# A change to a kernel

A Trainium2 kernel in raw Bass. Each change is traced through the code before it is run; then its result is given, and at the end why.

## The inputs

From the reference program:

~~~python
D_MODEL = 1024
BATCH = 1
SEQ = 1024
DEPTH = 1
D_MIX = D_MODEL
RWKV_HEAD = 64
RWKV_HEADS = 8
RWKV_WIDTH = RWKV_HEADS * RWKV_HEAD
DECAY_LORA = 64
ICLR_LORA = 64
GATE_LORA = 128
MLA_HEADS = 8
MLA_NOPE = 64
MLA_ROPE = 32
MLA_V = 64
MLA_WIDTH = MLA_HEADS * MLA_V
Q_LORA = 384
KV_LORA = 256
ROPE_BASE = 10000.0
ATTN_BLOCK = 128
D_FF = 4 * D_MODEL
ALPHA = (2 * DEPTH) ** 0.25
BETA = (8 * DEPTH) ** -0.25
LN_EPS = 1e-5
RMS_EPS = 1e-6
GN_EPS = 64e-5
RWKV_SPLITS = [RWKV_WIDTH, RWKV_WIDTH, RWKV_WIDTH, DECAY_LORA, ICLR_LORA, GATE_LORA]
MLA_SPLITS = [Q_LORA, KV_LORA, MLA_ROPE]
RWKV_COLS = sum(RWKV_SPLITS)
MLA_COLS = sum(MLA_SPLITS)
IN_COLS = RWKV_COLS + MLA_COLS
kernel_name = "hymba_rwkv7_mla_deepnorm_layer"
_drawn_inputs = setup_inputs
def setup_inputs(seed: int = 0) -> dict:
    key = jax.random.key(seed)
    ks = jax.random.split(key, 26)
    f32 = jnp.float32
    nrm = lambda k, shape, s: jax.random.normal(k, shape, f32) * s
    L = DEPTH
    x = jax.random.normal(ks[0], (BATCH, SEQ, D_MODEL), f32)
    offset = jax.random.randint(ks[1], (BATCH, 1), 0, 4096, dtype=jnp.int32)
    positions = (offset + jnp.arange(SEQ, dtype=jnp.int32)[None, :]).astype(jnp.int32)
    return {
        "x": x,
        "positions": positions,
        "w_in": nrm(ks[2], (L, D_MODEL, IN_COLS), D_MODEL ** -0.5),
        "shift_mu": jax.random.uniform(ks[3], (L, RWKV_COLS), f32),
        "decay_w0": jax.random.uniform(ks[4], (L, RWKV_WIDTH), f32, -5.0, 1.0),
        "decay_w2": nrm(ks[5], (L, DECAY_LORA, RWKV_WIDTH), 0.1),
        "iclr_a0": nrm(ks[6], (L, RWKV_WIDTH), 0.5),
        "iclr_a2": nrm(ks[7], (L, ICLR_LORA, RWKV_WIDTH), 0.1),
        "gate_g2": nrm(ks[8], (L, GATE_LORA, RWKV_WIDTH), GATE_LORA ** -0.5),
        "k_k": 0.85 + nrm(ks[9], (L, RWKV_WIDTH), 0.05),
        "k_a": 1.0 + nrm(ks[10], (L, RWKV_WIDTH), 0.05),
        "r_k": nrm(ks[11], (L, RWKV_HEADS, RWKV_HEAD), 0.1),
        "lnx_g": 1.0 + nrm(ks[12], (L, RWKV_WIDTH), 0.1),
        "lnx_b": nrm(ks[13], (L, RWKV_WIDTH), 0.01),
        "q_norm_g": 1.0 + nrm(ks[14], (L, Q_LORA), 0.1),
        "w_uq": nrm(ks[15], (L, Q_LORA, MLA_HEADS * (MLA_NOPE + MLA_ROPE)), Q_LORA ** -0.5),
        "kv_norm_g": 1.0 + nrm(ks[16], (L, KV_LORA), 0.1),
        "w_ukv": nrm(ks[17], (L, KV_LORA, MLA_HEADS * (MLA_NOPE + MLA_V)), KV_LORA ** -0.5),
        "w_out": nrm(ks[18], (L, D_MIX, D_MODEL), BETA * D_MIX ** -0.5),
        "ln1_g": 1.0 + nrm(ks[19], (L, D_MODEL), 0.1),
        "ln1_b": nrm(ks[20], (L, D_MODEL), 0.01),
        "w_ffn1": nrm(ks[21], (L, D_MODEL, D_FF), D_MODEL ** -0.5),
        "w_ffn2": nrm(ks[22], (L, D_FF, D_MODEL), BETA * D_FF ** -0.5),
        "ln2_g": 1.0 + nrm(ks[23], (L, D_MODEL), 0.1),
        "ln2_b": nrm(ks[24], (L, D_MODEL), 0.01),
    }
def setup_inputs(seed=0):
    import zlib
    import numpy as np
    out = dict(_drawn_inputs(seed))
    spreads = {}
    factors = {'decay_w2': 5.632,
     'k_k': 61.592,
     'k_a': 17.667,
     'lnx_g': 8.275,
     'lnx_b': 64.0,
     'q_norm_g': 8.0,
     'kv_norm_g': 7.917,
     'ln1_b': 5.671,
     'ln2_b': 5.711}
    for name, (base, spread) in spreads.items():
        noise = np.random.default_rng([zlib.crc32(name.encode()), seed]).standard_normal(out[name].shape)
        drawn = base * np.exp(spread * noise) if base else spread * noise
        out[name] = __import__('jax').numpy.asarray(drawn.astype(out[name].dtype))
    for name, factor in factors.items():
        out[name] = (out[name] * factor).astype(out[name].dtype)
    return out
~~~

## The kernel

This version passes the check below. Parts that the changes do not touch are left out, as marked.

~~~python
from contextlib import ExitStack
import numpy as np
import concourse.bass as bass
from concourse import mybir
ALU = mybir.AluOpType
ACT = mybir.ActivationFunctionType
F32 = mybir.dt.float32
F32R = mybir.dt.float32r
I32 = mybir.dt.int32
AX_X = mybir.AxisListType.X
P = 128
D = 1024
S = 1024
KT = D // P
TT = S // P
HALF = 512
NH = 8
HD = 64
ROPE = 32
RW = NH * HD
RT = RW // P
# ... lines 22 to 24 left out
T_R, T_K, T_V, T_WA, T_G, T_CQ, T_CKV, T_PE = 0, 4, 8, 12, 13, 14, 17, 19
# ... lines 26 to 28 left out
CH = 64
NC_ = S // CH
EXP_M05 = float(np.exp(-0.5))
# ... lines 32 to 50 left out
class Steps:
# ... lines 52 to 56 left out
    def mark(self, ins):
        ins.then_inc(self.sem, 1)
        self.n += 1
        return self.n
    def wait(self, n=None):
        self.eng.wait_ge(self.sem, self.base + (self.n if n is None else n))
# ... lines 63 to 71 left out
    def at(self, name, kb, shape, dtype=F32):
        return self.nc.alloc_sbuf_tensor_at(name, shape, dtype, offset=BASE + int(kb * KB))
def sems(nc, ctx, *names):
    return [ctx.enter_context(nc.semaphore(n)) for n in names]
def project3(nc, outs, w_hi, w_lo, r_hi, r_lo, tiles):
    for kt in range(tiles):
# ... lines 78 to 82 left out
def split2(nc, dve, raw, hi, lo, hi_sem, count, lo_sem):
    nc.vector.tensor_copy(hi, raw).then_inc(hi_sem, 1)
    dve.wait_ge(hi_sem, count)
    nc.vector.tensor_tensor(lo, raw, hi.bitcast(F32), ALU.subtract).then_inc(lo_sem, 1)
# ... lines 87 to 104 left out
def input_projection(nc, mem, k, t, x, w_in, positions):
# ... lines 106 to 111 left out
    hT, cols, ident, ps = k.hT, k.cols, k.ident, k.ps
# ... lines 113 to 138 left out
    undecay = mem.at("undecay_tile", 34, [P, NC_, CH])
    cum = mem.at("cum_tile", 74, [P, NC_, CH])
    decay = mem.at("decay_tile", 78, [P, NC_, CH])
# ... lines 142 to 147 left out
    Z, A_, W, X = 4, 6, 6, 4
    SUM_BANK = (0, 0, 2, 2)
    pe32, sw32, rot64 = slice(64, 96), slice(96, 128), slice(64, 128)
    own = (slice(0, 64), slice(64, P))
# ... lines 152 to 164 left out
    with ExitStack() as ctx:
# ... lines 166 to 191 left out
        def _(sp):
# ... lines 193 to 224 left out
            for n in range(TRIPS):
# ... lines 226 to 244 left out
                if 0 <= c < RT:
                    sp.wait_ge(blend_done, c + 1)
                    sp.dma_start(k.key_d[:, c, :], hT[:, T_K + c, :]).then_inc(key_out, 16)
# ... lines 248 to 353 left out
        def _(act):
            A = nc.scalar.activation
            for n in range(2 * KT):
                g, kt = divmod(n, KT)
                act.wait_ge(xT_ready, n + 1)
                A(x_hi[:, kt, g * HALF:(g + 1) * HALF], ps[:, kt, :], ACT.Copy).then_inc(xhi_done, 1)
            act.wait_ge(keep_done, 1)
            def evict(n, j):
# ... lines 362 to 365 left out
                A(place(n, j), flat(2 * j), ACT.Identity, scale=keep[:, slab:slab + 1]).then_inc(h_scaled[j], 1)
# ... lines 367 to 377 left out
            def round_latents(cs):
                for c in cs:
                    act.wait_ge(normed, c + 1)
                    A(k.lat_hi[c][:], hT[:, T_CQ + c, :], ACT.Copy).then_inc(latents_hi, 1)
            def rates(c):
# ... lines 383 to 394 left out
                A(all_of(beta[c % 2]), flat(A_), ACT.Sigmoid, bias=cols[:, C_A0 + c:C_A0 + c + 1]).then_inc(rate_done, 1)
# ... lines 396 to 400 left out
            def decays(c):
# ... lines 402 to 404 left out
                A(decay[:], cum[:], ACT.Exp, scale=-EXP_M05).then_inc(decayed, 1)
            def undecays(c):
                act.wait_ge(blend_done, c + 1)
                A(undecay[:], cum[:], ACT.Exp, scale=EXP_M05).then_inc(decayed, 1)
# ... lines 409 to 416 left out
            for n, (tile0, tiles, _, _) in enumerate(LATENTS):
# ... lines 418 to 421 left out
                A(square[:, n:n + tiles, :], hT[:, tile0:tile0 + tiles, :], ACT.Square).then_inc(squared, 1)
            evict(3, 0)
            for n, (_, _, _, width) in enumerate(LATENTS):
                act.wait_ge(sum_mm, n + 1)
                act.wait_ge(init, 2)
                A(root[n][:], flat(4 + 2 * n), ACT.Sqrt, scale=1.0 / width, bias=rms_eps[:]).then_inc(rooted, 1)
            act.wait_ge(h_mixed[0], 4)
            A(hT[0:64, T_WA, :], hT[0:64, T_WA, :], ACT.Tanh).then_inc(tanh_done, 1)
# ... lines 430 to 463 left out
            for raw, hi, _ in (k.w_rot, k.w_key):
                A(hi[:], raw[:], ACT.Copy).then_inc(up_hi, 1)
            evict(TRIPS - 1, 1)
        @block.vector
        def _(dve):
# ... lines 469 to 482 left out
            def angles_a():
# ... lines 484 to 487 left out
                step.wait()
                step.mark(V.tensor_scalar(a, a, col(C_FREQ), None, ALU.mult))
                step.wait()
                step.mark(V.tensor_scalar(u, a, 1.0 / PI2, MAGIC, ALU.mult, ALU.add))
                step.wait()
                step.mark(V.tensor_scalar(u, u, MAGIC, None, ALU.subtract))
                step.wait()
                step.mark(V.scalar_tensor_tensor(a, u, -C1, a, ALU.mult, ALU.add))
            def angles_b():
                a, u = trig[rot64, :], turns[rot64, :]
                for c in (C2, C3):
                    step.wait()
                    step.mark(V.scalar_tensor_tensor(a, u, -c, a, ALU.mult, ALU.add))
                step.wait()
                step.mark(V.tensor_scalar(a, a, PI_BELOW, -PI_BELOW, ALU.min, ALU.max))
                step.wait()
                step.mark(V.scalar_tensor_tensor(turns[pe32, :], trig[pe32, :], -1.0, trig[pe32, :], ALU.mult, ALU.max))
                step.wait()
                V.tensor_scalar(trig[pe32, :], turns[pe32, :], -1.0, float(np.pi / 2), ALU.mult, ALU.add)\
                    .then_inc(sin_in, 1)
            def add_squares():
                for j in range(2):
                    dve.wait_ge(h_mixed[j], 3)
                for n, (_, tiles, _, _) in enumerate(LATENTS):
                    dve.wait_ge(squared, n + 1)
                    for c in range(1, tiles):
                        if c > 1:
                            step.wait()
                        ins = V.tensor_tensor(square[:, n, :], square[:, n, :], square[:, n + c, :], ALU.add)
# ... lines 517 to 519 left out
            def rotate_key():
                dve.wait_ge(sin_out, 1)
                step.mark(V.tensor_scalar(trig[rot64, :], trig[rot64, :], cols[rot64, C_SIGN:C_SIGN + 1], None, ALU.mult))
                step.wait()
                step.mark(V.tensor_tensor(key_rot[pe32, :], hT[pe32, T_PE, :], trig[pe32, :], ALU.mult))
                step.mark(V.tensor_tensor(turns[pe32, :], hT[sw32, T_PE, :], trig[sw32, :], ALU.mult))
                step.wait()
# ... lines 527 to 530 left out
            def normalise(n):
                step.wait()
# ... lines 533 to 542 left out
            def key_norm(c):
                dve.wait_ge(keys_rooted, c + 1)
                step.mark(V.tensor_scalar(norm[:, c, :, :], norm[:, c, :, :], 1e-12, None, ALU.max))
                step.wait()
                V.reciprocal(norm[:, c, :, :], norm[:, c, :, :]).then_inc(norm_done, 1)
            def decay_sum(c):
# ... lines 549 to 554 left out
                step.wait()
                step.mark(V.memset(chunked(reset[:])[:, :, 0:1], 0.0))
                step.wait()
# ... lines 558 to 571 left out
            def decay_keys(c):
                dve.wait_ge(decayed, 2 * c + 1)
                dve.wait_ge(beta_done, c + 1)
                V.tensor_tensor(kk[:, :, 1:CH], kk[:, :, 1:CH], decay[:, :, 0:CH - 1], ALU.mult).then_inc(keys_decayed, 1)
# ... lines 576 to 620 left out
        def _(pool):
            G = nc.gpsimd
            def widen(c):
                pool.wait_ge(norm_done, c + 1)
                pool.wait_ge(cum_done, c + 1)
                out, src = widened(norm, wide, c)
                G.tensor_copy(out, src).then_inc(wide_done, 1)
            def blend(c):
                pool.wait_ge(key_rate, c + 1)
                pool.wait_ge(kk_done, c + 1)
                G.tensor_tensor(hT[:, T_K + c, :], hT[:, T_K + c, :], rate[:], ALU.mult).then_inc(blend_done, 1)
            def undecay_beta(c):
                pool.wait_ge(decayed, 2 * c + 2)
                pool.wait_ge(beta_done, c + 1)
                G.tensor_tensor(beta[c % 2][:], beta[c % 2][:], undecay[:], ALU.mult).then_inc(beta_ready, 1)
# ... lines 636 to 639 left out
def mla(nc, mem, k, t):
    input_projection(nc, mem, k, t, *k.layer_in)
    hT, ident, ones, ps = k.hT, k.ident, k.ones, k.ps
    ym_hi, ym_lo = k.ym_hi, k.ym_lo
# ... lines 644 to 651 left out
    w_nope = up_weights(mem, "w_nope", 106, 197, [P, QLT, NH, HD])
    w_val = up_weights(mem, "w_val", 82, 6, [P, KVLT, NH, HD])
    solve = mem.at("solve", 82, [P, RT, SB, SB])
    solved = mem.at("solved", 86, [P, RT, SB, SB])
    outer = mem.at("outer", 190, [P, RT, 64])
    k.own_merge = mem.at("own_merge", 111, [P, 12, CH], I32)
# ... lines 658 to 663 stand in the diff
    blocks = lambda x, c: x.rearrange("(c n e) -> c n e", c=RT, n=P)[c][:, 0:SB * CH]\
        .rearrange("n (i j) -> n i j", j=CH)[:, :, 0:SB]
    cos4, sin4 = mem.at("cos4", 191, [P, S]), mem.at("sin4", 203, [P, S])
# ... lines 667 to 670 left out
    k.att_v, k.att_sum = mem.at("att_v", 203, [P, HALF]), mem.at("att_sum", 205, [P, HALF])
    k.att_out = mem.at("att_out", 191, [P, HALF])
    k.att_hi, k.att_lo = mem.at("att_hi", 193, [P, HALF], F32R), mem.at("att_lo", 195, [P, HALF], F32R)
    causal = mem.at("causal", 1.5, [P, P])
    causal_r = mem.at("causal_r", 2, [P, P], F32R)
    ident_r = mem.at("ident_r", 2.5, [P, P], F32R)
    top = mem.at("row_max", 3, [P, TT])
# ... lines 678 to 683 stand in the diff
    clear_parts = [rows[a:min(a + P, rows.shape[0]), :]
                   for rows in (x.rearrange("(a d) -> a d", d=HALF) for x in (k.inv_d, k.inv_t_d))
                   for a in range(0, rows.shape[0], P)]
    A, O = (0, 1), (6, 7)
    T = ((2, 3), (4, 5))
    PAIRS = ((2, 3), (4, 5), (6, 7))
    flat = lambda pair, rows=slice(0, P): ps[rows, pair[0]:pair[0] + 2, :].rearrange("p b n -> p (b n)")
    lo64, hi64, pe32, sw32 = slice(0, 64), slice(64, 128), slice(64, 96), slice(96, 128)
    ONE = slice(96, 97)
    halves = [slice(b * HALF, (b + 1) * HALF) for b in range(2)]
# ... lines 694 to 703 left out
    PLACE = {name: (n % 3, n // 3) for n, name in enumerate(FRONT)}
    STAGED = (("key", 0), ("nope", 0), ("rope", 0), ("rope", 1), ("nope", 1), ("key", 1)) + tuple(LATE.values())
    STAGE = {name: (n % 2, n) for n, name in enumerate(STAGED)}
    def pieces(name):
        kind, i = name
        j, _ = STAGE[name]
        rows = ROPE if kind == "rope" else HD
# ... lines 711 to 713 left out
        for src, sets_, far in ((stage_hi[j], k_hi if kind == "key" else q_hi, 0),
                                (stage_lo[j], k_lo if kind == "key" else q_lo, 1)):
# ... lines 716 to 731 left out
    with ExitStack() as ctx:
        solve_in, solve_done, x_out, small_in, first_in = sems(
            nc, ctx, "b_solve_in", "b_solve_done", "b_x_out", "b_small_in", "b_first_in")
        causal_in, key_ready, causal_rr, ones_set, consts_set, zeroed, zeros_out, turns_in, reloaded = sems(
# ... lines 736 to 739 left out
        made = sems(nc, ctx, "b_made0", "b_made1", "b_made2")
        late_made, rot_out, turn_in, turned, rot_sum, staged_hi, staged_lo, values_taken = sems(
            nc, ctx, "b_late_made", "b_rot_out", "b_turn_in", "b_turned", "b_rot_sum", "b_staged_hi", "b_staged_lo",
# ... lines 743 to 749 stand in the diff
        st_ready, exp_done, pv_done, o_read, y_ready, y_split, y_moved = sems(
            nc, ctx, "b_st_ready", "b_exp_done", "b_pv_done", "b_o_read", "b_y_ready", "b_y_split", "b_y_moved")
        block = ctx.enter_context(nc.Block())
        @block.sync
        def _(sp):
# ... lines 755 to 763 left out
            def turn(i):
# ... lines 765 to 767 left out
                for a in range(P // 16):
                    src = 16 * (a ^ 1)
                    sp.dma_start(rope_b[16 * a:16 * a + 16, :], rot_raw[src:src + 16, :]).then_inc(turn_in, 16)
            def stage_leaves(name):
# ... lines 772 to 774 left out
                for dst, src in pieces(name):
                    dst = dst.bitcast(F32) if dst.dtype == F32R else dst
                    sp.dma_start(dst, src.bitcast(F32)).then_inc(stage_out[j], 16)
            def load(h):
# ... lines 779 to 782 left out
                for n, (q, kk) in enumerate(((q_hi, k_hi), (q_lo, k_lo))):
                    for dst, src in ((q[z][0:HD, :], nope_d[n][HD * h:HD * (h + 1), :]),
                                     (q[z][HD:HD + ROPE, :], rope_d[n][ROPE * h:ROPE * (h + 1), :]),
                                     (kk[z][0:HD, :], key_d[n][HD * h:HD * (h + 1), :])):
                        sp.dma_start(dst.bitcast(F32), src).then_inc(set_in[z], 16)
# ... lines 788 to 796 left out
            for part in clear_parts:
                sp.dma_start(part, zeros[0:part.shape[0], :]).then_inc(zeros_out, 16)
# ... lines 799 to 802 left out
            for h in range(NH - 1):
# ... lines 804 to 807 left out
                if h == 4:
# ... lines 809 to 811 left out
                    for dst, src in ((hT[:, T_K:T_K + RT, :], k.key_d), (hT[:, T_R:T_R + RT, :], k.r_d),
                                     (k.kk_all[:], k.kk_d)):
                        sp.dma_start(dst, src).then_inc(reloaded, 16)
                    for p in range(2):
                        own = slice(64 * p, 64 * p + 64)
                        sp.dma_start(k.own_merge[own, :, :], t["merge"][own, :, own]).then_inc(small_in, 16)
                        sp.dma_start(k.eye[own, :], t["ident"][own, own]).then_inc(small_in, 16)
                    sp.dma_start(k.mask[:], t["chunk_mask"]).then_inc(small_in, 16)
                if h == 5:
                    sp.wait_ge(solve_done, 2)
                    for c in range(RT):
                        sp.dma_start(blocks(k.inv_t_d, c), solve[:, c, :, :]).then_inc(x_out, 16)
                        sp.dma_start(blocks(k.inv_d, c), solved[:, c, :, :]).then_inc(x_out, 16)
                if h >= 5:
                    sp.wait_ge(st_ready, TT * (h + 1))
                    dst, src = ((k.cum_all, k.cum_d), (k.beta_all, k.beta_d))[h - 5]
                    sp.dma_start(dst[:], src).then_inc(reloaded, 16)
                if h == 6:
                    sp.wait_ge(x_out, 32 * RT)
                    for x, dst in zip((k.inv_t_d, k.inv_d, k.low_d), k.first_tiles):
                        for p in range(2):
                            own = slice(64 * p, 64 * p + 64)
# ... lines 834 to 839 stand in the diff
                sp.wait_ge(y_split, 2 * h + 2)
                for b in range(2):
# ... lines 842 to 848 stand in the diff
        @block.tensor
        def _(pe):
            mm = nc.tensor.matmul
# ... lines 852 to 927 left out
            def m_item(h):
                for b in range(2):
                    take(h, "m", b)
                    if b == 0:
                        pe.wait_ge(m_ready, h + 1)
# ... lines 933 to 1003 left out
        def _(act):
            A_ = nc.scalar.activation
# ... lines 1006 to 1010 left out
            def stage_product(name):
# ... lines 1012 to 1014 left out
                A_(stage_hi[j][:], flat(PAIRS[pair]), ACT.Copy).then_inc(staged_hi, 1)
            def stage_late(h):
                j = stage_free(LATE[h])
                act.wait_ge(late_made, h)
                A_(stage_hi[j][:], flat(A), ACT.Copy).then_inc(staged_hi, 1)
            def stage_rope(i):
                j = stage_free(("rope", i))
                act.wait_ge(rot_sum, i + 1)
                A_(stage_hi[j][:], rope_a[:], ACT.Copy).then_inc(staged_hi, 1)
            def rotary_out(i):
# ... lines 1025 to 1029 left out
                A_(rot_raw[:], flat(PAIRS[pair]), ACT.Copy).then_inc(rot_out, 1)
# ... lines 1031 to 1037 left out
            def row(h):
                act.wait_ge(item[0], USES[0] * (h + 1))
                A_(q_hi[h % SETS][ONE, 0:HALF], ps[0:1, A[0], :], ACT.Copy).then_inc(row_ready[0], 1)
            def sweep(h, more):
                late = h + 1 in LATE
                for kt in range(TT):
# ... lines 1044 to 1046 left out
                    A_(probs[kt % 3][:, kt * P:S], flat(T[kt % 2])[:, kt * P:S], ACT.Exp, scale=SCALE)\
                        .then_inc(exp_done, 1)
                    if late and kt == 0:
# ... lines 1050 to 1055 stand in the diff
                v_rows, s_rows = (lo64, hi64) if h % 2 == 0 else (hi64, lo64)
                for b in range(2):
                    A_(k.att_sum[64 * b:64 * b + 64, :], ps[s_rows, O[b], :], ACT.Copy)
                for b in range(2):
                    last = A_(k.att_v[64 * b:64 * b + 64, :], ps[v_rows, O[b], :], ACT.Copy)
# ... lines 1061 to 1065 left out
            A_(w_nope[1][:], w_nope[0][:], ACT.Copy).then_inc(nope_hi, 1)
# ... lines 1067 to 1069 left out
            A_(w_val[1][:], w_val[0][:], ACT.Copy).then_inc(val_hi, 1)
# ... lines 1071 to 1085 left out
        def _(dve):
# ... lines 1087 to 1096 left out
            def rest(name, banks=None):
                j, n = STAGE[name]
                dve.wait_ge(staged_hi, n + 1)
                src = rope_a[:] if name[0] == "rope" else flat(banks or PAIRS[PLACE[name][0]])
                V.tensor_tensor(stage_lo[j][:], src, stage_hi[j][:].bitcast(F32), ALU.subtract).then_inc(staged_lo, 1)
# ... lines 1102 to 1107 left out
            def max_row(h):
# ... lines 1109 to 1111 left out
                step.wait()
                V.tensor_scalar(top_r[:], top[:], -1.0, None, ALU.mult).then_inc(m_ready, 1)
                dve.wait_ge(item[1], USES[1] * (h + 1))
                V.tensor_copy(q_hi[h % SETS][ONE, HALF:S], ps[0:1, A[1], :]).then_inc(row_ready[1], 1)
            def invert(h, n):
                cut = slice(P * n, P * (n + 1))
                dve.wait_ge(o_read, h + 1)
                V.reciprocal(k.att_sum[:, cut], k.att_sum[:, cut]).then_inc(inverted, 1)
            dve.wait_ge(nope_hi, 1)
            V.tensor_tensor(w_nope[2][:], w_nope[0][:], w_nope[1][:].bitcast(F32), ALU.subtract).then_inc(nope_split, 1)
            rest(("key", 0))
            dve.wait_ge(val_hi, 1)
            V.tensor_tensor(w_val[2][:], w_val[0][:], w_val[1][:].bitcast(F32), ALU.subtract).then_inc(val_split, 1)
# ... lines 1125 to 1133 left out
            step.wait()
# ... lines 1135 to 1146 left out
            for h in range(NH - 1):
# ... lines 1148 to 1150 left out
                    maxima(h + 1, qts)
                    if h and n is not None:
                        invert(h - 1, n)
# ... lines 1154 to 1159 stand in the diff
            def head_leaves(h):
                pool.wait_ge(inverted, 4 * (h + 1))
                if h:
                    pool.wait_ge(y_moved, 64 * h)
                G.tensor_tensor(k.att_out[:], k.att_v[:], k.att_sum[:], ALU.mult).then_inc(y_ready, 1)
                pool.wait_ge(y_ready, h + 1)
                G.tensor_tensor(k.att_hi[:], k.att_out[:], ones[:, 0:1].to_broadcast([P, HALF]), ALU.mult)\
                    .then_inc(y_split, 1)
                pool.wait_ge(y_split, 2 * h + 1)
                G.tensor_tensor(k.att_lo[:], k.att_out[:], k.att_hi[:].bitcast(F32), ALU.subtract).then_inc(y_split, 1)
# ... lines 1170 to 1179 left out
            def solve_steps(js):
                for j in js:
                    shape = [P, RT, j, SB - 1 - j]
                    part = outer[:, :, 0:j * (SB - 1 - j)].rearrange("p c (a b) -> p c a b", a=j)
                    step.mark(G.tensor_tensor(part, solve[:, :, 0:j, j:j + 1].to_broadcast(shape),
                                              solve[:, :, j:j + 1, j + 1:SB].to_broadcast(shape), ALU.mult))
                    step.wait()
# ... lines 1187 to 1193 stand in the diff
                if h < 4:
                    solve_steps(range(SB - 2 - 4 * h, max(SB - 6 - 4 * h, 0), -1))
                if h == 4:
# ... lines 1197 to 1200 left out
def widened(stats, wide, c):
    src = stats[:, c, :, :].rearrange("p t h -> p (t h)").rearrange("p (a o) -> p a o", o=1)
# ... lines 1203 to 1205 left out
        at = tt % 4 * P
# ... lines 1207 to 1213 left out
def rwkv_chunks(nc, mem, k):
    ident, ps = k.ident, k.ps
    hT, cum, kk_all, beta, mask, merge = k.hT, k.cum_all, k.kk_all, k.beta_all, k.mask, k.own_merge
    at = [118.0]
    def new(name, shape, dtype=F32, copies=1):
        out = []
        size = -(-int(np.prod(shape[1:])) * 4 // 32) * 32 / KB
        for n in range(copies):
            if at[0] < 158 and at[0] + size > 142:
                at[0] = 158.0
            out.append(mem.at(f"{name}{n}", at[0], shape, dtype))
# ... lines 1225 to 1234 stand in the diff
                         for first, name in zip(k.first_tiles, ("inverse_t", "inverse", "low_t")))
    bk_tok = new("bk_tok", [P, 2, RT, CH], copies=2)
    v_tok = new("v_tok", tile, copies=2)
    u = new("u", tile)
    state = new("state", tile, copies=2)
    prod = new("product", tile)
    rhs = new("rhs", tile)
    state_sum = new("state_sum", tile)
# ... lines 1243 to 1246 left out
    own = (slice(0, 64), slice(64, P))
    B, K, A_, R = 0, 1, 0, 1
    B_SA, B_RY, B_T1, B_X, B_KS, B_B, B_BKT, B_V = range(8)
    Y0, XT0 = RT, RT
    cols = lambda c: slice(c * CH, (c + 1) * CH)
    view = lambda bank, n=RT, at=0: ps[:, bank, at * CH:(at + n) * CH].rearrange("p (c n) -> p c n", n=CH)
    now = lambda m: slice(m * CH, (m + 1) * CH)
    with ExitStack() as ctx:
        exps, kd_ready, rd_ready, scores_mm, tr_done, sc_ready, tok_ready = sems(
            nc, ctx, "d_exps", "d_kd_ready", "d_rd_ready", "d_scores_mm", "d_tr_done", "d_sc_ready", "d_tok_ready")
        t1_mm, t1_out, xt_mm, x_up, xt_up = sems(
            nc, ctx, "d_t1_mm", "d_t1_out", "d_xt_mm", "d_x_up", "d_xt_up")
        rhs_mm, rhs_ready, sa_mm, sa_ready, s_mm, state_ready, y_mm, y_out, v_ready = sems(
# ... lines 1260 to 1266 stand in the diff
        def _(sp):
            for n in range(4):
                part = slice(n * S // 4, (n + 1) * S // 4)
                sp.dma_start(hT[:, T_V:T_V + RT, part], k.v_d[:, :, part]).then_inc(v_in[n], 16)
            sp.dma_start(k.gate[:], k.later).then_inc(gate_in, 16)
            for m in range(1, NC_):
                if m >= 3:
                    sp.wait_ge(sa_mm, m - 2)
                for x, dst in ((k.inv_t_d, inv_t), (k.inv_d, inv), (k.low_d, low_t)):
                    for p in range(2):
                        sp.dma_start(dst[m % 3][own[p], :, :], matrices(x)[:, m, p].rearrange("c r j -> r c j"))\
                            .then_inc(base_in[m % 3], 16)
            sp.wait_ge(gate_in, 16)
            sp.wait_ge(state_ready, 12)
            for j in range(3):
                sp.dma_start(k.wout_raw[j][:], k.w_out[4 + j]).then_inc(w_out_in, 16)
            sp.wait_ge(w_out_in, 48)
        @block.tensor
        def _(pe):
# ... lines 1286 to 1321 left out
            def y_step(n):
                q, a = n % 2, n % 3
                for c in range(RT):
                    for p in range(2):
                        mm(ps[own[p], B_RY, cols(Y0 + c)], state[q][own[p], c, :], rd[a][own[p], c, :],
                           start=True, stop=False)
                    for p in range(2):
                        mm(ps[own[p], B_RY, cols(Y0 + c)], v_tok[q][own[p], c, :], ks[q][own[p], c, R, :],
                           start=False, stop=False)
                    for p in range(2):
                        last = mm(ps[own[p], B_RY, cols(Y0 + c)], u[own[p], c, :], bs[q][own[p], c, :],
                                  start=False, stop=True)
# ... lines 1334 to 1342 stand in the diff
                        mm(ps[own[p], B_KS, cols(2 * c + A_)], kd[q][own[p], c, :], kk_all[own[p], c, now(m)],
                           start=True, stop=True)
                    for p in range(2):
                        mm(ps[own[p], B_KS, cols(2 * c + R)], kd[q][own[p], c, :], rd[a][own[p], c, :],
                           start=True, stop=True)
                    for p in range(2):
                        last = mm(ps[own[p], B_B, cols(c)], beta[own[p], c, now(m)], rd[a][own[p], c, :],
                                  start=True, stop=True)
                last.then_inc(scores_mm, 1)
            def transposes(m):
                q = m % 2
# ... lines 1354 to 1362 stand in the diff
                           start=True, stop=True)
# ... lines 1364 to 1369 stand in the diff
                last.then_inc(tr_done, 1)
            def product(bank, lhsT, rhs_of, at=0):
                for c in range(RT):
                    for p in range(2):
                        last = mm(ps[own[p], bank, cols(at + c)], lhsT[own[p], c, :], rhs_of[own[p], c, :],
                                  start=True, stop=True)
# ... lines 1376 to 1384 stand in the diff
                if ahead:
                    pe.wait_ge(t1_out, LEVELS * m + 1)
                    if m >= 1:
                        pe.wait_ge(xt_up, LEVELS * m)
                    product(B_X, inv_t[z], prod)
                    product(B_X, prod, inv_t[z], XT0).then_inc(xt_mm, 1)
                if chain:
                    sa_step(n)
                if ahead:
                    pe.wait_ge(x_up, m + 1)
                    product(B_T1, low_t[z], inv[z]).then_inc(t1_mm, 1)
                if chain:
                    state_step(n)
                if ahead:
                    pe.wait_ge(t1_out, LEVELS * m + 2)
                    pe.wait_ge(xt_up, LEVELS * m + 1)
                    product(B_X, prod, inv_t[z], XT0).then_inc(xt_mm, 1)
                if chain:
                    y_step(n)
# ... lines 1404 to 1409 stand in the diff
                stage(m, m > 0, m < NC_)
        @block.scalar
# ... lines 1412 to 1421 stand in the diff
                act.wait_ge(t1_mm, n + 1)
                if n >= 1:
                    act.wait_ge(xt_mm, n)
                A(prod[:], view(B_T1), ACT.Copy).then_inc(t1_out, 1)
            def u_step(n):
# ... lines 1427 to 1429 left out
                A(u[:], view(B_SA), ACT.Copy).then_inc(sa_ready, 1)
            def y_leave(n):
                act.wait_ge(y_mm, n + 1)
                A(y_all[:, :, now(n)], view(B_RY, at=Y0), ACT.Copy).then_inc(y_out, 1)
            def tokens_step(m):
                act.wait_ge(tr_done, m + 1)
                if m >= 2:
                    act.wait_ge(y_mm, m - 1)
# ... lines 1438 to 1447 stand in the diff
                if m:
                    u_step(m - 1)
                if m < NC_:
                    product_out(LEVELS * m + 1)
                if m:
                    y_leave(m - 1)
                if 0 < m < NC_:
                    tokens_step(m)
        @block.vector
        def _(dve):
            V = nc.vector
            step = k.dve_steps.on(dve)
# ... lines 1460 to 1466 stand in the diff
                dve.wait_ge(rhs_mm, n + 1)
                if n >= 1:
                    dve.wait_ge(sa_mm, n)
                V.tensor_copy(rhs[:], view(B_RY)).then_inc(rhs_ready, 1)
            def state_out(n):
                dve.wait_ge(s_mm, n + 1)
                step.mark(V.tensor_tensor(state_sum[:], state[n % 2][:], view(B_SA), ALU.add))
                step.wait()
# ... lines 1475 to 1482 left out
            def mask_step(m):
# ... lines 1484 to 1488 left out
                until = mask[:, CH:P].rearrange("p (o n) -> p o n", o=1).to_broadcast([P, RT, CH])
                V.tensor_tensor(ks[q][:].rearrange("p c a t -> p c (a t)"),
                                ps[:, B_KS, :].rearrange("p (c n) -> p c n", n=P), both, ALU.mult)
# ... lines 1492 to 1497 stand in the diff
                if n == 0:
                    step.wait()
                    step.mark(V.tensor_tensor(k.att_out[:], k.att_v[:], k.att_sum[:], ALU.mult))
                elif n == 1:
                    step.wait()
                    step.mark(V.tensor_copy(k.att_hi[:], k.att_out[:]))
                    step.wait()
                else:
                    src, part = slice(64 * (n - 2), 64 * (n - 1)), slice((n - 2) * HALF, (n - 1) * HALF)
# ... lines 1507 to 1515 stand in the diff
                    rhs_out(m - 1)
                if m < NC_:
                    dve.wait_ge(xt_mm, LEVELS * m + 1)
                    merged(inv[m % 3], FIRST, 0).then_inc(x_up, 1)
# ... lines 1520 to 1528 left out
                if m < NC_ - 1:
                    r_step(m + 1)
                if 1 <= m < 5:
                    invert_sums(m - 1)
                if 5 <= m < 9:
                    last_head_split(m - 5)
# ... lines 1535 to 1545 stand in the diff
    a = step.mark(nc.vector.bn_stats(stats[:, 0, :], rows[:, 0:HALF]))
    step.mark(nc.vector.bn_stats(stats[:, 1, :], rows[:, HALF:D]))
    step.wait()
# ... lines 1549 to 1553 left out
def mix_ffn(nc, mem, k, t, out):
    ps, x1, ident = k.ps, k.x1, k.ident
    HK = KT // 2
    NU = DFF // (2 * P)
    NP = NU // 2
    LO, HI = slice(0, HALF), slice(HALF, S)
# ... lines 1560 to 1566 left out
    hT, cols, y_all, ones_block = k.hT, k.cols, k.outputs_from, k.ones_block
    square = [mem.at(f"dev_square{j}", 86 + 2 * j, [P, HALF]) for j in range(2)]
    full = [mem.at(f"yr_full{j}", 203 + 2 * j, [P, HALF]) for j in range(2)]
    scale = mem.at("gn_scale", 4.625, [P, RT, TT, 2])
# ... lines 1571 to 1671 left out
    B_OF = ((0, 0), (0, 1), (1, 1), (0, 0), (1, 0), (1, 1), (1, 0))
# ... lines 1673 to 1682 left out
    with ExitStack() as ctx:
# ... lines 1684 to 1711 left out
        def _(sp):
# ... lines 1713 to 1737 left out
            def load2(q):
# ... lines 1739 to 1744 left out
                rows, cols = B_OF[i]
                src = t["w_ffn2"][rows * NP + p][:, :, (LO, HI)[cols]]
                dst = slot[:, p, :, :] if i == 0 and p >= 2 else stage[r]["b_raw"][:]
                sp.dma_start(dst, src).then_inc(stage_in[r], 16)
# ... lines 1749 to 2032 left out
        def _(act):
# ... lines 2034 to 2056 left out
            def widen(h, c):
# ... lines 2058 to 2060 left out
                src = scale[:, c, 4 * h:4 * h + 4, :].rearrange("p t h -> p (t h)").rearrange("p (a o) -> p a o", o=1)
                A(square[c % 2][:].rearrange("p (a d) -> p a d", d=HD), src.to_broadcast([P, TT, HD]), COPY).then_inc(wide_done, 1)
# ... lines 2063 to 2114 left out
            def high_t(n, kt):
                made = {1: t1_made, 2: t2_made, 3: t3_made, 4: t4_made}[n]
                src = {1: b12_raw[:, kt, :], 2: xt_raw[:, kt, :], 3: t3_raw[:, kt, :], 4: xt_raw[:, HK + kt, :]}[n]
                dst = x_hi[:, kt, HI] if n == 1 else t_hi[n][:, kt, :]
                act.wait_ge(made, kt + 1)
                A(dst, src, COPY).then_inc(t_split[n][0], 1)
# ... lines 2121 to 2145 left out
            def high2(q):
# ... lines 2147 to 2152 left out
                src = slot[:, p, :, :] if i in (1, 2) or (i == 0 and p >= 2) else s["b_raw"][:]
                A(s["b_hi"][:], src, COPY).then_inc(hi2, 1)
# ... lines 2155 to 2194 left out
        def _(dve):
# ... lines 2196 to 2198 left out
            def w_low(u, i):
                raw, hi, lo = wset(u)[0][i]
                dve.wait_ge(hi_w, split_base(u) + i + 1)
                V.tensor_tensor(lo[:], raw, hi[:].bitcast(F32), ALU.subtract).then_inc(lo_w, 1)
            V.memset(gn_eps[:], GN_EPS).then_inc(e_init, 1)
            def dot_step(c):
                V.scalar_tensor_tensor(hT[:, T_K + c, :], hT[:, T_R + c, :], cols[:, C_RK + c:C_RK + c + 1],
                                       hT[:, T_K + c, :], ALU.mult, ALU.mult).then_inc(dot_in, 1)
# ... lines 2207 to 2215 left out
            def invert(h):
                dve.wait_ge(gn_root, h + 1)
                V.reciprocal(scale[:, :, 4 * h:4 * h + 4, :], scale[:, :, 4 * h:4 * h + 4, :]).then_inc(gn_scaled, 1)
            def out_step(h, c):
# ... lines 2220 to 2224 left out
                step.wait()
                step.mark(V.scalar_tensor_tensor(at, at, cols[:, C_LB + c:C_LB + c + 1], hT[:, T_V + c, half[h]],
                                                 ALU.add, ALU.add))
                step.wait()
# ... lines 2229 to 2256 left out
            def normalise(tt):
                dve.wait_ge(sd_done, tt + 1)
                step.mark(V.reciprocal(sd1[:, tt:tt + 1], sd1[:, tt:tt + 1]))
                step.wait()
                V.tensor_scalar(x1[:, tt, :], x1[:, tt, :], mean_var1[:, tt, 0:1], sd1[:, tt:tt + 1],
                                ALU.subtract, ALU.mult).then_inc(scaled, 1)
# ... lines 2263 to 2304 left out
            step.wait()
            V.scalar_tensor_tensor(last, last, sd1[:, tt], bias1[:], ALU.mult, ALU.add).then_inc(last_normed, 1)
            w_low(1, 0)
            def second_half(kt):
# ... lines 2309 to 2314 left out
                V.tensor_tensor(t3_raw[:, kt, :], ps[:, b22_bank(kt), :], b12_raw[:, kt, :], ALU.subtract).then_inc(t3_made, 1)
            def low_t(n, kt):
                src = {1: b12_raw[:, kt, :], 2: xt_raw[:, kt, :], 3: t3_raw[:, kt, :], 4: xt_raw[:, HK + kt, :]}[n]
# ... lines 2318 to 2338 left out
            def low2(q, h):
# ... lines 2340 to 2345 left out
                src = slot[:, p, :, :] if i in (1, 2) or (i == 0 and p >= 2) else s["b_raw"][:]
# ... lines 2347 to 2554 left out
    mem = Memory(nc)
# ... lines 2556 to 2561 left out
    k.hT = mem.at("hT", 38, [P, SLABS, S])
    k.ym_hi = mem.at("ym_hi", 6, [P, RT, S], F32R)
    k.ym_lo = mem.at("ym_lo", 22, [P, RT, S], F32R)
# ... lines 2565 to 2591 left out
        k.ps = ctx.enter_context(nc.psum_tensor("banks", [P, 8, HALF], F32))
# ... lines 2593 to 2650 left out
~~~

## The check

Each version is built for the chip and then run in the instruction-level simulator with its race detector on. The run must end, and the outputs must be finite and agree with the reference within bounds. A version can fail by a data race, a semaphore race, a deadlock, NaN or inf, wrong values, a read of memory that it has not written, or a refusal by the build. The simulator fills memory that was never written with NaN and refuses most reads of bytes that still belong to an earlier tile.

## Change 1, to the kernel above

~~~diff
--- before.py
+++ after.py
@@ -658,6 +658,8 @@
     k.eye = mem.at("eye", 114, [P, CH])
     k.mask = mem.at("mask", 114.25, [P, P])
     k.first_tiles = [mem.at(n, 115 + j, [P, RT, CH]) for j, n in enumerate(("inverse_t_0", "inverse_0", "low_t_0"))]
+    k.first_decay, k.first_undecay, k.first_kd, k.first_rd = (
+        mem.at(n, 86 + j, [P, RT, CH]) for j, n in enumerate(("decay_0", "undecay_0", "k_undecayed_0", "r_decayed_0")))
     k.kk_all = mem.at("kk_all", 94, [P, RT, S])
     k.beta_all = mem.at("beta_all", 142, [P, RT, S])
     k.cum_all = mem.at("cum_all", 174, [P, RT, S])
@@ -678,6 +680,7 @@
     tops = mem.at("row_max_parts", 3.25, [P, 2, TT])
     top_r = mem.at("neg_row_max_r", 3.125, [P, TT], F32R)
     zeros = mem.at("zeros", 112, [P, HALF])
+    own_hi = mem.at("own_hi", 112, [P, HALF], F32R)
     dram = lambda name, shape: nc.dram_tensor(name, shape, F32, kind="Internal").ap()
     nope_d, rope_d, key_d = ([dram(f"{n}_d{j}", [NH * rows, S]) for j in range(2)]
                              for n, rows in (("nope", HD), ("rope", ROPE), ("kn", HD)))
@@ -743,7 +746,7 @@
             "b_values_taken")
         stage_out = sems(nc, ctx, "b_stage_out0", "b_stage_out1")
         set_in = sems(nc, ctx, "b_set_in0", "b_set_in1", "b_set_in2")
-        m_ready, inverted = sems(nc, ctx, "b_m_ready", "b_inverted")
+        m_ready, inverted, first_exps = sems(nc, ctx, "b_m_ready", "b_inverted", "b_first_exps")
         item = sems(nc, ctx, "b_item0", "b_item1")
         a_free = sems(nc, ctx, "b_a_free0", "b_a_free1")
         row_ready = sems(nc, ctx, "b_row_ready0", "b_row_ready1")
@@ -834,6 +837,8 @@
                             sp.dma_start(dst[own, :, :], matrices(x)[:, 0, p].rearrange("c r j -> r c j"))\
                                 .then_inc(first_in, 16)
                 rows = slice(64 * (h % 2), 64 * (h % 2) + 64)
+                if h == NH - 2:
+                    break
                 if h == 2:
                     sp.wait_ge(zeros_out, 16 * len(clear_parts))
                     sp.wait_ge(late_made, len(LATE))
@@ -842,7 +847,7 @@
                     for dst, src in ((ym_hi, k.att_hi), (ym_lo, k.att_lo)):
                         sp.dma_start(dst[rows, h // 2, halves[b]].bitcast(F32), src[64 * b:64 * b + 64, :].bitcast(F32))\
                             .then_inc(y_moved, 16)
-            sp.wait_ge(y_moved, 64 * (NH - 1))
+            sp.wait_ge(y_moved, 64 * (NH - 2))
             sp.wait_ge(reloaded, 16 * 5)
             sp.wait_ge(small_in, 16 * 5)
             sp.wait_ge(first_in, 16 * 6)
@@ -1050,6 +1055,13 @@
                         stage_late(h + 1)
                     if more and kt == (6 if late else 5):
                         row(h + 1)
+                    if not more and kt == 4:
+                        act.wait_ge(reloaded, 16 * 5)
+                        act.wait_ge(x_out, 32 * RT)
+                        A_(k.first_decay[:], k.cum_all[:, :, 0:CH], ACT.Exp, scale=-EXP_M05)
+                        A_(k.first_undecay[:], k.cum_all[:, :, 0:CH], ACT.Exp, scale=EXP_M05).then_inc(first_exps, 1)
+                if not more:
+                    return
                 act.wait_ge(pv_done, TT * (h + 1))
                 if h:
                     act.wait_ge(y_ready, h)
@@ -1154,6 +1166,23 @@
                 max_row(h + 1)
             for n in range(4):
                 invert(NH - 2, n)
+            def own_leaves():
+                rows, tile = lo64, RT - 1
+                dve.wait_ge(inverted, 4 * (NH - 1))
+                dve.wait_ge(y_split, 2 * (NH - 2))
+                step.mark(V.tensor_tensor(k.att_out[:], k.att_v[:], k.att_sum[:], ALU.mult))
+                dve.wait_ge(zeros_out, 16 * len(clear_parts))
+                step.wait()
+                step.mark(V.tensor_copy(own_hi[:], k.att_out[:]))
+                step.wait()
+                for b in range(2):
+                    src = slice(64 * b, 64 * b + 64)
+                    V.tensor_copy(ym_hi[rows, tile, halves[b]], k.att_out[src, :])
+                    V.tensor_tensor(ym_lo[rows, tile, halves[b]], k.att_out[src, :], own_hi[src, :].bitcast(F32), ALU.subtract)
+            own_leaves()
+            dve.wait_ge(first_exps, 1)
+            V.tensor_tensor(k.first_rd[:], hT[:, T_R:T_R + RT, 0:CH], k.first_decay[:], ALU.mult)
+            V.tensor_tensor(k.first_kd[:], hT[:, T_K:T_K + RT, 0:CH], k.first_undecay[:], ALU.mult)
         @block.gpsimd
         def _(pool):
             G = nc.gpsimd
@@ -1187,7 +1216,7 @@
                     rest = solve[:, :, 0:j, j + 1:SB]
                     step.mark(G.tensor_tensor(rest, rest, part, ALU.add))
                     step.wait()
-            for h in range(NH - 1):
+            for h in range(NH - 2):
                 head_leaves(h)
                 if h == 0:
                     pool.wait_ge(solve_in, 16 * RT)
@@ -1225,10 +1254,10 @@
             at[0] += size
         return out if copies > 1 else out[0]
     tile = [P, RT, CH]
-    decay = new("decay", tile, copies=3)
-    undecay = new("undecay", tile, copies=2)
-    kd = new("k_undecayed", tile, copies=2)
-    rd = new("r_decayed", tile, copies=3)
+    decay = [k.first_decay] + new("decay", tile, copies=2)
+    undecay = [k.first_undecay, new("undecay", tile)]
+    kd = [k.first_kd, new("k_undecayed", tile)]
+    rd = [k.first_rd] + new("r_decayed", tile, copies=2)
     ks = new("k_scores", [P, RT, 2, CH], copies=2)
     bs = new("b_scores", tile, copies=2)
     inv_t, inv, low_t = ([first] + new(name, tile, copies=2)
@@ -1260,7 +1289,8 @@
             nc, ctx, "d_rhs_mm", "d_rhs_ready", "d_sa_mm", "d_sa_ready", "d_s_mm", "d_state_ready", "d_y_mm",
             "d_y_out", "d_v_ready")
         base_in = sems(nc, ctx, "d_base_in0", "d_base_in1", "d_base_in2")
-        gate_in, centred, w_out_in = sems(nc, ctx, "d_gate_in", "d_centred", "d_w_out_in")
+        gate_in, centred, w_out_in, sums_left, values_left = sems(
+            nc, ctx, "d_gate_in", "d_centred", "d_w_out_in", "d_sums_left", "d_values_left")
         v_in = sems(nc, ctx, *(f"d_v_in{n}" for n in range(4)))
         block = ctx.enter_context(nc.Block())
         @block.sync
@@ -1334,9 +1364,9 @@
                 last.then_inc(y_mm, 1)
             def scores_step(m):
                 q, a = m % 2, m % 3
-                pe.wait_ge(kd_ready, m + 1)
-                pe.wait_ge(rd_ready, m + 1)
                 if m >= 1:
+                    pe.wait_ge(kd_ready, m)
+                    pe.wait_ge(rd_ready, m)
                     pe.wait_ge(sc_ready, m)
                 for c in range(RT):
                     for p in range(2):
@@ -1354,9 +1384,8 @@
                 if m >= 1:
                     pe.wait_ge(tok_ready, m)
                 else:
-                    pe.wait_ge(centred, 1)
-                if m % 4 == 0:
-                    pe.wait_ge(v_in[m // 4], 16)
+                    pe.wait_ge(sums_left, 2)
+                    pe.wait_ge(values_left, 2)
                 for c in range(RT):
                     for p in range(2):
                         mm(ps[own[p], B_BKT, cols(B * RT + c)], beta[own[p], c, now(m)], k.eye[own[p], :],
@@ -1364,6 +1393,11 @@
                     for p in range(2):
                         mm(ps[own[p], B_BKT, cols(K * RT + c)], kd[q][own[p], c, :], k.eye[own[p], :],
                            start=True, stop=True)
+                if m == 0:
+                    pe.wait_ge(centred, 1)
+                if m % 4 == 0:
+                    pe.wait_ge(v_in[m // 4], 16)
+                for c in range(RT):
                     for p in range(2):
                         last = mm(ps[own[p], B_V, cols(c)], hT[own[p], T_V + c, now(m)], centre[own[p], :],
                                   start=True, stop=True)
@@ -1376,9 +1410,8 @@
                 return last
             def stage(m, chain, ahead):
                 n, z = m - 1, m % 3
-                if ahead:
-                    if m:
-                        pe.wait_ge(base_in[z], 96 * (m // 3 + (z > 0)))
+                if ahead and m:
+                    pe.wait_ge(base_in[z], 96 * (m // 3 + (z > 0)))
                     product(B_T1, low_t[z], inv[z]).then_inc(t1_mm, 1)
                 if chain:
                     rhs_step(n)
@@ -1404,6 +1437,7 @@
                 if ahead and m:
                     scores_step(m)
                     transposes(m)
+            product(B_T1, low_t[0], inv[0]).then_inc(t1_mm, 1)
             scores_step(0)
             transposes(0)
             for m in range(NC_ + 1):
@@ -1412,10 +1446,11 @@
         def _(act):
             A = nc.scalar.activation
             def exp_step(m):
-                if m >= 2:
-                    act.wait_ge(kd_ready, m - 1)
                 if m >= 3:
+                    act.wait_ge(kd_ready, m - 2)
                     act.wait_ge(state_ready, m - 1)
+                if m == 2:
+                    act.wait_ge(tr_done, 1)
                 A(decay[m % 3][:], cum[:, :, now(m)], ACT.Exp, scale=-EXP_M05)
                 A(undecay[m % 2][:], cum[:, :, now(m)], ACT.Exp, scale=EXP_M05).then_inc(exps, 1)
             def product_out(n):
@@ -1438,10 +1473,12 @@
                 A(v_tok[m % 2][:], view(B_V), ACT.Copy).then_inc(v_ready, 1)
                 A(bk_tok[m % 2][:].rearrange("p a c n -> p (a c) n"), view(B_BKT, 2 * RT), ACT.Copy)\
                     .then_inc(tok_ready, 1)
-            exp_step(0)
+            A(k.att_sum[own[0], :], ps[own[0], B_BKT, :], ACT.Copy).then_inc(sums_left, 1)
+            A(k.att_v[own[0], :], ps[own[1], B_BKT, :], ACT.Copy).then_inc(values_left, 1)
+            product_out(0)
             tokens_step(0)
             for m in range(NC_ + 1):
-                if m < NC_:
+                if 0 < m < NC_:
                     product_out(LEVELS * m)
                 if m < NC_ - 1:
                     exp_step(m + 1)
@@ -1460,7 +1497,7 @@
             def r_step(m):
                 if m >= 3:
                     dve.wait_ge(y_mm, m - 2)
-                dve.wait_ge(exps, m + 1)
+                dve.wait_ge(exps, m)
                 V.tensor_tensor(rd[m % 3][:], hT[:, T_R:T_R + RT, now(m)], decay[m % 3][:], ALU.mult)\
                     .then_inc(rd_ready, 1)
             def rhs_out(n):
@@ -1492,6 +1529,8 @@
                 V.tensor_tensor(bs[q][:], view(B_B), until, ALU.mult).then_inc(sc_ready, 1)
             def invert_sums(n):
                 part = slice(P * n, P * (n + 1))
+                dve.wait_ge(sums_left, 2)
+                dve.wait_ge(values_left, 2)
                 step.mark(V.reciprocal(k.att_sum[:, part], k.att_sum[:, part]))
             def last_head_split(n):
                 rows, tile = slice(HD, P), RT - 1
@@ -1507,9 +1546,10 @@
                     step.mark(V.tensor_copy(k.ym_hi[rows, tile, part], k.att_out[src, :]))
                     step.mark(V.tensor_tensor(k.ym_lo[rows, tile, part], k.att_out[src, :],
                                               k.att_hi[src, :].bitcast(F32), ALU.subtract))
+            V.tensor_copy(k.att_sum[own[1], :], ps[own[0], B_V, :]).then_inc(sums_left, 1)
+            V.tensor_copy(k.att_v[own[1], :], ps[own[1], B_V, :]).then_inc(values_left, 1)
             V.tensor_scalar(centre[:], k.eye[:], -1.0 / HD, None, ALU.add).then_inc(centred, 1)
             V.memset(state[0][:], 0.0).then_inc(state_ready, 1)
-            r_step(0)
             mask_step(0)
             for m in range(NC_ + 1):
                 if m:
@@ -1535,11 +1575,11 @@
         @block.gpsimd
         def _(pool):
             G = nc.gpsimd
-            for m in range(NC_):
+            for m in range(1, NC_):
                 if m >= 2:
                     pool.wait_ge(tr_done, m - 1)
                     pool.wait_ge(scores_mm, m - 1)
-                pool.wait_ge(exps, m + 1)
+                pool.wait_ge(exps, m)
                 G.tensor_tensor(kd[m % 2][:], hT[:, T_K:T_K + RT, now(m)], undecay[m % 2][:], ALU.mult)\
                     .then_inc(kd_ready, 1)
 def layer_norm_stats(nc, dve, step, rows, stats, mean_var):
~~~

### Trace

1. Hunks in order.
- mla: `k.first_decay`, `first_undecay`, `first_kd`, `first_rd` at 86, 87, 88, 89.
- mla: `own_hi` at 112, [P, HALF] F32R.
- mla: new semaphore `first_exps`.
- Sync: the loop breaks at h = 6 before the head's moves; final `y_moved` target 64*6.
- Scalar: in the last sweep at kt 4, two Exp of chunk 0; then `return` without reading banks 6 and 7.
- Vector: `own_leaves()` for head 6, then `first_rd` and `first_kd`.
- Pool: `head_leaves` for six heads only.
- chunks: slot 0 of decay, undecay, kd and rd is the first tile; `sums_left` and `values_left` are new; waits on `kd_ready`, `rd_ready` and `exps` fall by one; T1 product 0 moves ahead of the loop; banks 6 and 7 are evacuated at the start; `transposes` splits its loop.
- chunks, Pool: the loop starts at 1.

2. Bytes of the first tiles. [P, 4, 64] fp32 is 1 KiB, so they fill 86 to 90. `solve` sits at 82 and `solved` at 86. Slab 12 of `hT` (T_WA) is 38+48 = 86 to 90. Does a write hit `solved` while it is still being read? Scalar waits `x_out` at 32*RT = 128. There are 8 DMAs of 16, so 128 is all of them, and `solve_done` 2 precedes them. This closes for `solved`, whose export is complete.

3. Inputs of chunk 0. `reloaded` at 80 is five loads: key, r and kk at h = 4, cum at h = 5, beta at h = 6. The beta load is issued before the `break`. Scalar waits for the full 80, and Vector waits `first_exps`, so `hT` T_R and T_K and both exps are visible to it. The load at h = 6 needs `st_ready` 56, which is head 6's sweep, already behind Scalar at head 7. No cycle appears.

4. Head 6 in `own_leaves`. It is even, so values go to rows 0:64 and tile 3, matching `h // 2` = 3. `inverted` 28 covers seven heads of four cuts. `y_split` 12 means Pool's head 5 has finished with `k.att_out`. Source rows 64:128 to destination 0:64 start on quadrant boundaries, and both SBUF inputs start at the same partition. `step.wait()` separates `att_out`, `own_hi` and their readers. These parts close.

5. Bytes of `own_hi`: 512 * 4 = 2048, so 112 to 114. Who else holds them? `zeros` at 112, whose reads end at `zeros_out`; Vector waits for that. Also:
`k.own_merge = mem.at("own_merge", 111, [P, 12, CH], I32)`
That is 12*64*4 = 3072 bytes, 111 to 114. The scale is confirmed by its neighbours: `eye` at 114 holds 256 bytes and `mask` starts at 114.25. So `own_hi` covers the last 2 KiB of `own_merge` in every partition.

6. When is `own_merge` written and read? At h = 4:
`sp.dma_start(k.own_merge[own, :, :], t["merge"][own, :, own]).then_inc(small_in, 16)`
for both partition halves. The `zeros` overlap was harmless because at h == 2 sync waits `zeros_out`, so the load comes after the last use of `zeros`. The reader is `merge = k.own_merge` in `rwkv_chunks`, the block that follows, so the load must survive to there.

7. Is the DVE write `step.mark(V.tensor_copy(own_hi[:], k.att_out[:]))` ordered against that DMA? Vector's printed waits in `own_leaves` are `inverted`, `y_split`, `zeros_out` and its own step. The DMA completes on `small_in`, whose only printed wait is sync's `sp.wait_ge(small_in, 16 * 5)` at the end of its stream. Nothing printed goes from there to Vector within the block. The Trainium skill's DMA page says that only the full completion semaphore shows that data has landed, and that DMAs through one engine are not ordered. Could that link sit in left-out lines? Lines 804-807 stand at the head of each trip and are not visible; no printed line of Vector waits on `small_in`. So the DMA write and the DVE write to 112..114 are unordered.

8. If an order existed by chance, would the result be right? The DMA first and `own_hi` second leaves the last 8 of 12 merge slices holding rounded attention values under another tile's name, and `merged(...)` in the chunks reads them. The opposite order spoils the residual in `ym_lo`. Neither is correct, so the fault is not only one of timing.

9. Banks 6 and 7. Head 7 is odd: sums in rows 0:64, values in 64:128. Scalar reads bank 6 into rows 0:64 and Vector reads bank 7 into rows 64:128, so they sit on different banks. The tensor engine's first product uses bank 2 and the scores use 4 and 5. `transposes(0)` waits `sums_left` 2 and `values_left` 2 before writing bank 6, and bank 7 comes later still. `invert_sums` waits for both as well. Closed.

10. Chunk counts. Exp steps 1..15 give `exps` = m after step m; `r_step(m)` and Pool wait m. `exp_step(3)` rewrites `undecay[1]` after `kd_ready` 1, which is kd of chunk 1. `exp_step(2)` rewrites `undecay[0]`, last read in the mla block. Pool at m = 2 rewrites `kd[0]` after `tr_done` 1 and `scores_mm` 1. `scores_step(1)` needs `kd_ready` 1. T1: `product_out(0)` meets `t1_mm` 1 before the loop and is not repeated at m = 0. The counts agree.

11. Weighing. The first conflict met is in the mla block: `own_hi` over `own_merge`, two writes with no printed wait on `small_in` between them. The later reading of foreign bytes in `merge` comes in the next block, and is what would remain if a hidden wait did order the writes. The expected first failure is a data race at `own_leaves`.

Verdict before the run: it fails with a data race (chance of passing: 4 in 100).

### Result

The version read memory that it had not written, or went out of bounds.

~~~text
RuntimeError: Attempt to read data for sbuf tensor own_merge_2186 (id: 118) accessed memory that's potentially conflicting with
  - own_hi_2220 (line 73, 
~~~

## Trying a fix

Steps 5 and 8 found it: the refused read is of own_merge_2186, whose bytes own_hi_2220 holds; the message is cut after "line 73". The rounded copy needs bytes outside `own_merge`: `k.att_hi` is idle once head 5's moves land, so Vector must wait for `y_moved` 384.

~~~diff
--- before.py
+++ after.py
@@ -681,5 +681,4 @@
     top_r = mem.at("neg_row_max_r", 3.125, [P, TT], F32R)
     zeros = mem.at("zeros", 112, [P, HALF])
-    own_hi = mem.at("own_hi", 112, [P, HALF], F32R)
     dram = lambda name, shape: nc.dram_tensor(name, shape, F32, kind="Internal").ap()
     nope_d, rope_d, key_d = ([dram(f"{n}_d{j}", [NH * rows, S]) for j in range(2)]
@@ -1172,12 +1171,12 @@
                 dve.wait_ge(y_split, 2 * (NH - 2))
                 step.mark(V.tensor_tensor(k.att_out[:], k.att_v[:], k.att_sum[:], ALU.mult))
-                dve.wait_ge(zeros_out, 16 * len(clear_parts))
+                dve.wait_ge(y_moved, 64 * (NH - 2))
                 step.wait()
-                step.mark(V.tensor_copy(own_hi[:], k.att_out[:]))
+                step.mark(V.tensor_copy(k.att_hi[:], k.att_out[:]))
                 step.wait()
                 for b in range(2):
                     src = slice(64 * b, 64 * b + 64)
                     V.tensor_copy(ym_hi[rows, tile, halves[b]], k.att_out[src, :])
-                    V.tensor_tensor(ym_lo[rows, tile, halves[b]], k.att_out[src, :], own_hi[src, :].bitcast(F32), ALU.subtract)
+                    V.tensor_tensor(ym_lo[rows, tile, halves[b]], k.att_out[src, :], k.att_hi[src, :].bitcast(F32), ALU.subtract)
             own_leaves()
             dve.wait_ge(first_exps, 1)
~~~

With `own_hi` gone, `own_merge` keeps its loaded words. `y_split` 12 covers Pool's accesses to `k.att_hi`, and `y_moved` 384 is the full total of six heads, so every DMA read of it has ended. Sync's head 5 trip shows no wait on `own_leaves`, so no cycle appears. The risk is a second fault hidden behind the first, in the shared first tiles or at the border between the blocks; passing is still more likely than not. Chance of passing: 77 in 100.

The patched version passed the check.

The pass confirms that the refused read came from the shared bytes; the patched version was not run on a chip. The patch cures the fault and keeps the whole change. It gives up an overlap: `own_hi` could be written while head 5's moves still read `k.att_hi`, and now Vector waits for all of them. The wait on `zeros_out` goes with the bytes it guarded. The printed code shows no other place to mend.

## Why change 1 failed

The check's text decides the case: most reads are refused where the bytes belong to another tile. Before the change `zeros` held them first, but sync waits for `zeros_out` at h == 2, before the load at h == 4, and nothing printed writes `zeros` later. On a chip the failing version's copy into `own_hi` clobbers the same table if it comes last, so real harm would follow (not run).

The trace in hindsight. Steps 5 and 6 found the right pair with the right bytes, and step 8 stated the harm behind the reported failure. The error lies in step 11 and in the last sentence of step 7. Step 7 rightly found no printed wait on the load's `small_in` ahead of the copy into `own_hi`, but that does not show that the two writes are unordered, and step 11 ranked a race first on that ground. The run reported no race there. Step 8 is also too strong about the opposite order: a load that lands after the copy spoils `ym_lo` only if it lands before the subtractions have read `own_hi`, and one that lands after them leaves both results right, so "Neither is correct" does not hold for every timing.

The better forecast was the foreign-tile read. The load is issued at h == 4, while the copy needs `dve.wait_ge(inverted, 4 * (NH - 1))`, after head 6, so the copy is likely the later write. The next block then reads `own_merge` through `merge`. Step 11 called this what would remain if a hidden wait did order the writes, although the check names it as a failure of its own. The patched version has no such overlap, so it has neither conflict.

To carry over. When a new tile is placed at a fixed address, list every tile whose bytes it covers and each one's writes and reads, including those in the next block. If an older tile is written before the new write and read after it, without being written again in between, forecast the foreign-tile read, and claim a race ahead of it only with further evidence.
